# A change to a kernel

A Trainium2 kernel in raw Bass. Each change is traced through the code before it is run; then its result is given, and at the end why.

## The inputs

From the reference program:

~~~python
D_MODEL = 1024
BATCH = 1
SEQ = 512
DEPTH = 1
DEC_BATCH = 8
DEC_SEQ = 4
PAST_LEN = 4096
PAGE_SIZE = 128
MIX_DIM = D_MODEL
CONV_DIM = MIX_DIM // 2
CONV_HEADS = 8
CONV_WIDTH = 3
SSM_DIM = MIX_DIM - CONV_DIM
SSM_GROUP = 16
SSM_GROUPS = SSM_DIM // SSM_GROUP
SSM_STATE = 64
IN_DIM = 3 * CONV_DIM + SSM_DIM
N_EXPERT_GROUPS = 4
EXPERTS_PER_GROUP = 8
N_EXPERTS = N_EXPERT_GROUPS * EXPERTS_PER_GROUP
TOP_K = 2
D_EXPERT = D_MODEL // 4
N_MOD = 6
EPS = 1e-6
DT_MIN = 1e-3
DT_MAX = 1e-1
kernel_name = 'hymba_conv_s5_hmoe_adaln_step'
~~~

The reference program's inputs, by name, type and shape:

~~~text
x_prompt: float32 [1, 512, 1024]
x_sample: float32 [8, 4, 1024]
state_conv: float32 [1, 8, 2, 512]
state_ssm_re: float32 [1, 8, 32, 64]
state_ssm_im: float32 [1, 8, 32, 64]
c_prompt: float32 [1, 1024]
c_sample: float32 [8, 1024]
w_ada: float32 [1, 1024, 6144]
b_ada: float32 [1, 6144]
norm1_g: float32 [1, 1024]
norm2_g: float32 [1, 1024]
w_in: float32 [1, 1024, 2048]
conv_w: float32 [1, 3, 512]
lambda_re: float32 [1, 32, 64]
lambda_im: float32 [1, 32, 64]
log_dt: float32 [1, 32]
ssm_b_re: float32 [1, 32, 64, 16]
ssm_b_im: float32 [1, 32, 64, 16]
ssm_c_re: float32 [1, 32, 16, 64]
ssm_c_im: float32 [1, 32, 16, 64]
ssm_d: float32 [1, 512]
w_glu: float32 [1, 512, 512]
b_glu: float32 [1, 512]
out_norm_conv_g: float32 [1, 512]
out_norm_ssm_g: float32 [1, 512]
w_out: float32 [1, 1024, 1024]
w_router_group: float32 [1, 1024, 4]
b_router_group: float32 [1, 4]
w_router_expert: float32 [1, 4, 1024, 8]
b_router_expert: float32 [1, 4, 8]
w_expert_gate: float32 [1, 32, 1024, 256]
w_expert_up: float32 [1, 32, 1024, 256]
w_expert_down: float32 [1, 32, 256, 1024]
final_norm_g: float32 [1024]
~~~

## The kernel

This version passes the check below. Parts that the changes do not touch are left out, as marked.

~~~python
from contextlib import ExitStack
import math
import concourse.bass as bass
from concourse import mybir
F32 = mybir.dt.float32
BF16 = mybir.dt.bfloat16
I32 = mybir.dt.int32
ALU = mybir.AluOpType
ACT = mybir.ActivationFunctionType
AX_X = mybir.AxisListType.X
P = 128
D = 1024
KT = D // P
NP_TOK, NB, NS = 512, 8, 4
NS_TOK = NB * NS
TOK = NP_TOK + NS_TOK
# ... lines 17 to 21 left out
FT = 4
CH = 8
NC = NP_TOK // CH
YC = NB + NC
UC = YC + NB
GR, GH, ST = 32, 16, 64
# ... lines 28 to 42 left out
STREAM = [("ada", 0, None, "b0", None), ("ada", 1, None, "b1", None), ("ada", 2, None, "h0", None), ("ada", 3, None, "late", None),
          ("in", 0, None, "T", None), ("ada", 4, 0, "h0", ("ada", 2)), ("ada", 4, 1, "h1", ("ada", 2)),
          ("in", 1, None, "b0", ("ada", 0)), ("in", 2, None, "b1", ("ada", 1)), ("ada", 5, 0, "h2", ("S", (1, 3))),
          ("ada", 5, 1, "h0", ("ada", 4)), ("ada", 6, 0, "h1", ("ada", 4)), ("ada", 6, 1, "h2", ("ada", 5)),
          ("ada", 7, 0, "h0", ("ada", 5)), ("ada", 7, 1, "h1", ("ada", 6)), ("ada", 8, 0, "h2", ("ada", 6)),
          ("in", 3, None, "b0", ("zc", (3, 1))), ("ada", 8, 1, "h0", ("ada", 7)), ("ada", 9, 0, "h1", ("ada", 7)),
          ("ada", 9, 1, "h2", ("ada", 8)), ("ada", 10, 0, "h0", ("ada", 8)), ("ada", 10, 1, "h1", ("ada", 9)),
          ("ada", 11, 0, "h2", ("ada", 9)), ("ada", 11, 1, "h0", ("ada", 10)), ("out", 0, None, "b1", ("zv", (3, 1))),
          ("glu", 0, None, "h0", ("ada", 11)), ("out", 1, None, "b0", ("zb", (3, 1)))]
BUFS = ("b0", "b1", "h0", "h1", "h2", "T", "late")
BLOCK_OF = {o[:3]: (o[3], sum(r[3] == o[3] for r in STREAM[:n + 1])) for n, o in enumerate(STREAM)}
ORDER = [4, 0, 1, 2, 3]
OUT_SEQ = ["ms00", "ms01", "mc11", "hT4", "mc20", "rl4", "ms10", "ms11", "mc21", "hT0", "mc30", "rl0", "ms20", "hT1",
           "ms21", "rl1", "mc31", "ms30", "ms31", "hT2", "rl2", "hT3", "rl3"]
def bank_jobs():
    jobs = [("ada", 0, "v")]
    for i in range(4):
        jobs += [("xT", (i, 0), "a"), ("xT", (i, 1), "v")]
    jobs += [("xTs", 0, "v")]
    jobs += [("ada", c, "v") for c in range(1, 4)] + [("modT", 0, "v")]
    jobs += [("zu", (f, h), "a") for f in range(FT) for h in range(2)]
    jobs += [("WT", (r, q), "a") for r in range(2) for q in range(4)]
    jobs += [("U1", (f, h), "a") for f in range(FT) for h in range(2)]
    jobs += [("G", (e, q), "a") for q in range(4) for e in range(2)]
    jobs += [("U2", q, "av"[q % 2]) for q in range(8)]
    jobs += [("S", (r, q), "v") for q in range(4) for r in range(2)]
    for f in range(FT):
        jobs += [("zc", (f, h), "a") for h in range(2)] + [("ada", 4 + f, "a")]
    for f in range(FT):
# ... lines 72 to 78 stand in the diff
    for step in OUT_SEQ:
        kind, i = step[:2], int(step[2])
        if kind == "hT":
            jobs += [("hT", (i, 0), "a"), ("hT", (i, 1), "a")]
        elif kind == "rl":
            jobs += [("rl", i, "v")]
        else:
            jobs += [(kind, (i, int(step[3])), "a" if kind == "mc" else "v")]
    jobs += [("pos", 0, "v")]
    return jobs
JOBS = bank_jobs()
JOB_OF = {(name, key): n for n, (name, key, _) in enumerate(JOBS)}
def emptied(n):
    owner = JOBS[n][2]
    return owner, sum(o == owner for _, _, o in JOBS[:n + 1])
def build(nc, t):
    ctx = ExitStack()
    with ctx:
        def sem(name):
            return ctx.enter_context(nc.semaphore(name))
        arena_start = -(-nc.sbuf_base // 32) * 32
        arena = ctx.enter_context(nc.sbuf_tensor("arena", [P, KB(207.5)], F32))
        banks = [ctx.enter_context(nc.psum_tensor(f"bank{b}", [P, 512], F32)) for b in range(8)]
        def at(k, *shape, rows=P, dt=F32):
            n = 1
            for s in shape:
                n *= s
            words = n if dt != BF16 else (n + 1) // 2
            v = arena[0:rows, KB(k):KB(k) + words]
            if dt != F32:
                v = v.bitcast(dt)
            if len(shape) == 1:
                return v
            names = "abcd"[:len(shape)]
            return v.rearrange(f"p ({' '.join(names)}) -> p {' '.join(names)}",
                               **{names[i]: shape[i] for i in range(1, len(shape))})
        def bc3(v, shape):
            for _ in range(len(shape) - v.ndim):
                v = v.unsqueeze(v.ndim)
            return v.to_broadcast(shape)
        block_buf = {"b0": at(0, KT, 512), "b1": at(16, KT, 512), "h0": at(32, KT, 512), "h1": at(40, FT, 512),
# ... lines 120 to 126 stand in the diff
        rot_a, rot_b = at(48, NJ, NC), at(52, NJ, NC)
        rot_w = [at(56, NJ, NC), at(60, NJ, NC)]
        mod_late = at(133, 8, QC)
# ... lines 130 to 141 stand in the diff
        h2T = [at(105, KT, P), at(109, KT, P)]
        hT = at(116, KT, TOK)
        gates = at(116, 4, D)
        WT = [at(133, NJ, P), at(141, NJ, P)]
        gates_s = at(133, 4, D, rows=NS_TOK)
        CA = [at(149, NJ, CH + 1, GH), at(158, NJ, CH + 1, GH)]
        u_ph = at(167, FT, CH, UC)
        x1 = at(149, 5, D)
        fg = at(169, D)
        par = at(177, 2560)
        u_pk = at(177, GR, UC)
        sg = at(177, FT, TOK)
        mod_first = at(187, 4, QC)
        E = [at(187, NJ, NC), at(191, NJ, NC)]
        yT = at(187, FT, TOK)
        h2 = [at(187, D), at(191, D)]
# ... lines 158 to 164 stand in the diff
        sqc = at(105, FT, TOK)
        ident = at(205, P)
        small = at(205.5, 512)
        fvec = small[:, 0:FT * 7].rearrange("p (f v) -> p f v", v=7)
        one = small[:, 28:29]
        modT = small[:, 32:32 + 2 * KT * ROWS].rearrange("p (m r) -> p m r", r=ROWS)
        cT = small[:, 176:176 + KT * ROWS].rearrange("p (k r) -> p k r", r=ROWS)
        sil_e = small[:, 248:248 + KT * ROWS].rearrange("p (k r) -> p k r", r=ROWS)
        a4 = [small[:, 320:336], small[:, 336:352]]
        r8 = small[:, 352:368]
        st_p = small[:, 432:464].rearrange("p (r j) -> p r j", r=2)
        ms = small[:, 384:389]
        rstd = small[:, 389:394]
# ... lines 178 to 183 stand in the diff
        def par_at(*shape):
            n = math.prod(shape)
            v = par[:, off[0]:off[0] + n]
            off[0] += n
            if len(shape) > 1:
                ax = "abc"[:len(shape)]
# ... lines 190 to 194 left out
        bc = par_at(4, NJ * GH)
        b_in = [bc[:, r, :].rearrange("p (j h) -> p j h", h=GH) for r in range(2)]
        c_in = [bc[:, 2 + r, :].rearrange("p (j h) -> p j h", h=GH) for r in range(2)]
        bb = [par_at(NJ, GH), par_at(NJ, GH)]
        pw = [par_at(NJ, CH + 1), par_at(NJ, CH + 1)]
        dt_, k_, r_, ang, sin_h, den, am1, fr, fi = (par_at(NJ) for _ in range(9))
# ... lines 201 to 231 left out
        xg = [at(105, D), at(109, D)]
        xT = [at(181, KT, ROWS2), at(185, KT, ROWS2)]
        yo = [at(189, D), at(193, D)]
# ... lines 235 to 237 left out
        y01 = [at(8 * i, 2, D) for i in range(5)]
        acc = [at(40 + 4 * i, D) for i in range(5)]
        x2 = [at(60 + 4 * i, D) for i in range(5)]
        junk = at(80, D)
        x1_back = [at(k, D) for k in (116, 120, 124, 133, 137)]
# ... lines 243 to 245 left out
        par_in, conv_in, wr_in, x_again = (sem(n) for n in ("par_in", "conv_in", "wr_in", "x_again"))
# ... lines 247 to 249 left out
        bank_free = {"a": sem("bank_free_act"), "v": sem("bank_free_dve")}
        dchain, achain, pchain = sem("dve_chain"), sem("act_chain"), sem("pool_chain")
        consts, small_set = sem("consts"), sem("small_set")
        silu_e, sil_ready = sem("silu_exp"), sem("sil_ready")
        ss_x, rstd_ready, xn_ready = sem("ss_x"), sem("rstd_ready"), sem("xn_ready")
# ... lines 255 to 267 stand in the diff
        msm_ready, mrstd_ready = sem("msm_ready"), sem("mrstd_ready")
        m4_scaled = sem("m4_scaled")
        x1_ready = sem("x1_ready")
        ss_x1, rstd1_ready, h2_ready = sem("ss_x1"), sem("rstd1_ready"), sem("h2_ready")
        h2_stored = [sem("h2_stored0"), sem("h2_stored1")]
        lg_ready, ex_ready, d_ready, dex_ready = sem("lg_ready"), sem("ex_ready"), sem("d_ready"), sem("dex_ready")
        moe_consts, mask_ready, route_ready = sem("moe_consts"), sem("mask_ready"), sem("route_ready")
        in_full = [[sem(f"in_full{s}_{h}") for h in range(2)] for s in range(NSLOT)]
# ... lines 276 to 292 left out
        mod_d = nc.dram_tensor("mod_rows", [ROWS, 4, D], F32, kind="Internal").ap()
        x1_d = nc.dram_tensor("x1_rows", [TOK, D], F32, kind="Internal").ap()
        h2_d = nc.dram_tensor("h2_rows", [TOK, D], F32, kind="Internal").ap()
        y_d = nc.dram_tensor("expert_rows", [2 * TOK, D], F32, kind="Internal").ap()
        def job(name, key=0):
            return JOB_OF[(name, key)]
        def bank(n):
            return banks[n % 8]
        def wait_full(eng, n):
            eng.wait_ge(bank_full, n + 1)
        def wait_emptied(eng, n):
            owner, count = emptied(n)
            eng.wait_ge(bank_free[owner], count)
        def count(p, c, each=1):
# ... lines 307 to 309 left out
        def arrived(p, k, each=1):
# ... lines 311 to 314 left out
        def _(sp):
            sp.dma_start(cT, t["cT"]).then_inc(c_loaded, 16)
            for dst, src in ((lam, t["lam"]), (bc, t["bc"])):
                sp.dma_start(dst, src).then_inc(par_in, 16)
            sp.dma_start(fvec, t["fvec"]).then_inc(row_in, 16)
            for i, (t0, rows) in enumerate(TILES):
                src = t["x_prompt"][t0:t0 + rows, :] if i < 4 else t["x_sample"]
                sp.dma_start(x_tok[0:rows, i, :], src).then_inc(x_in[i], 16)
            def quarters(dst, row, blocks, done):
                src = row.rearrange("r (c j n) -> r c j n", c=blocks, j=4)
                for j in range(4):
                    sp.dma_start(dst[32 * j:32 * (j + 1), :, :], src[0:1, :, j, :].partition_broadcast(32)).then_inc(done, 16)
            for kind, c, part, b, after in STREAM:
                if after is not None:
                    wait_full(sp, job(*after))
# ... lines 330 to 333 left out
                sp.dma_start(block_buf[b][:, 0:kts, :], src.rearrange("p (k n) -> p k n", k=kts)).then_inc(block_in[b], 16)
# ... lines 335 to 340 left out
            def load(k):
                s = k % NSLOT
                for h in range(2):
                    sp.dma_start(slot[s][h], t["w_exp"][k][:, 2048 * h:2048 * h + 2048].rearrange("p (k n) -> p k n", k=4)
                                 ).then_inc(in_full[s][h], 16)
            def load_down(k):
                s = k % NSLOT
                for h in range(2):
                    a = KT * 512 + D * h
                    sp.dma_start(slot[s][2 + h], t["w_exp"][k][:, a:a + D]).then_inc(down_full[s], 16)
            def load_rest(p):
                for k in range(NSLOT, NE):
                    sp.wait_ge(gu_done, count(p, (k - NSLOT) // 2 + 1))
                    load(k)
                sp.wait_ge(down_done, count(p, PAIRS - 1))
                sp.dma_start(at(116, 2, D), x1_d[0:2 * P, :].rearrange("(i p) d -> p i d", i=2)).then_inc(x1_landed, 16)
                for i, (t0, n) in enumerate(TILES):
                    if i >= 2:
                        sp.dma_start(x1_back[i][0:n, :], x1_d[t0:t0 + n, :]).then_inc(x1_landed, 16)
            wait_full(sp, job("YT", (3, 1)))
            sp.wait_ge(states_ready, 1)
# ... lines 362 to 371 stand in the diff
            sp.wait_ge(x1_stored, 16 * 5)
            load(5)
            load_down(5)
            load_rest(0)
            sp.wait_ge(route_ready, 1)
            passes = sp.value_load(npass[0:1, 0:1], min_val=1, max_val=RANKS)
            with sp.If(passes > 1):
                with sp.Fori(1, passes) as p:
                    sp.wait_ge(pass_open, p + 1)
                    load(0)
                    load_down(0)
                    sp.wait_ge(x1_landed, p * 64)
                    for k in range(1, NSLOT):
                        load(k)
                        load_down(k)
                    load_rest(p)
            def store_y(i):
                t0, n = TILES[i]
                sp.wait_ge(y_ready, i + 1)
                dst = t["y_prompt"][t0:t0 + n, :] if i < 4 else t["y_sample"]
                sp.dma_start(dst, x2[i][0:n, :]).then_inc(y_out, 16)
            sp.dma_start(gates[:, 3, :], mod_d[0:1, 3, :].partition_broadcast(P)).then_inc(gt2_in, 16)
            sp.wait_ge(x1_landed, passes * 64)
            for b in range(NB):
                sp.dma_start(gates_s[NS * b:NS * (b + 1), 3, :],
                             mod_d[1 + b:2 + b, 3, :].partition_broadcast(NS)).then_inc(gt2_in, 16)
            sp.wait_ge(pass_open, passes + 1)
            for i, (t0, n) in enumerate(TILES):
                sp.dma_start(y01[i][0:n], y_d[2 * t0:2 * (t0 + n), :].rearrange("(t k) d -> t k d", k=2)).then_inc(y_in[i], 16)
            for i in range(5):
                store_y(i)
            sp.wait_ge(y_out, 16 * 5)
        @block.gpsimd
        def _(pool):
            def link(ins):
                link.n += 1
                ins.then_inc(pchain, 1)
                pool.wait_ge(pchain, link.n)
            link.n = 0
            def power(out, sums, tmp_, width, done):
                link(pool.tensor_scalar(tmp_, sums, 1.0 / width, EPS, ALU.mult, ALU.add))
                pool.tensor_tensor(out, tmp_, half[0:out.shape[0], 0:out.shape[1]], ALU.pow).then_inc(done, 1)
            link(pool.memset(ident, 0.0))
            pool.affine_select(out=ident, in_=ident, compare_op=ALU.not_equal, fill=1.0, base=0,
                               pattern=[[-1, P]], channel_multiplier=1).then_inc(consts, 1)
            pool.memset(one, 1.0).then_inc(consts, 1)
            pool.memset(small[:, 384:414], 1.0).then_inc(small_set, 1)
            link(pool.memset(half, -0.5))
# ... lines 420 to 433 stand in the diff
            pool.wait_ge(scan_done, 1)
            pool.dma_start(t["o_ssm_p"], small[:, 432:464]).then_inc(state_out, 16)
            pool.wait_ge(cv_ready, 1)
            pool.dma_start(t["o_conv_p"], cv_p[:, :, NP_TOK:NP_TOK + 2]).then_inc(state_out, 16)
            pool.dma_start(t["o_conv_s"], cv_s[:, :, :, NS:NS + 2]).then_inc(state_out, 16)
# ... lines 439 to 445 left out
            flat = gates[:, 0:3, :].rearrange("p v n -> p (v n)")
            flat_s = gates_s[:, 0:3, :].rearrange("p v n -> p (v n)")
            pool.dma_start(flat, rows[0:1, :].partition_broadcast(P)).then_inc(gates_in, 16)
            for b in range(NB):
                pool.dma_start(flat_s[NS * b:NS * (b + 1), :],
# ... lines 451 to 457 stand in the diff
            pool.dma_start(fg, t["final_g"]).then_inc(x_again, 16)
            pool.dma_start(wr, t["w_router"]).then_inc(wr_in, 16)
            pool.dma_start(br, t["b_router"]).then_inc(wr_in, 16)
            wait_full(pool, job("ss", 0))
            link(pool.memset(tri, 1.0))
# ... lines 463 to 470 left out
            pool.sem_inc(moe_consts, 1)
            pool.wait_ge(msm_ready, 1)
            pool.tensor_tensor(rstd_m, ms_m, half, ALU.pow).then_inc(mrstd_ready, 1)
            for p, i in enumerate(ORDER):
                t0, n = TILES[i]
                pool.wait_ge(ss_x1, p + 1)
                power(rstd[0:n, i:i + 1], ms[0:n, i:i + 1], ms[0:n, i:i + 1], D, rstd1_ready)
                pool.wait_ge(h2_ready, p + 1)
                pool.dma_start(h2_d[t0:t0 + n, :], h2[p % 2][0:n, :]).then_inc(h2_stored[p % 2], 16)
                pool.dma_start(x1_d[t0:t0 + n, :], x1[0:n, i, :]).then_inc(x1_stored, 16)
            wait_full(pool, job("rl", ORDER[-1]))
            for b in range(2):
                link(pool.memset(xg[b], 0.0))
            pool.wait_ge(h2_stored[0], 16 * 3)
            pool.wait_ge(h2_stored[1], 16 * 2)
            pool.wait_ge(route_ready, 1)
            passes = pool.value_load(npass[0:1, 0:1], min_val=1, max_val=RANKS)
            def gather(p, c):
# ... lines 489 to 491 left out
                pool.sem_inc(rows_go, 1)
                pool.indirect_dma_start(
                    out=xg[c % 2], out_offset=None, in_=h2_d[:, :],
                    in_offset=bass.IndirectOffsetOnAxis(ap=idx[:, c, 1:2], axis=0),
                    bounds_check=TOK - 1, oob_is_err=False).then_inc(gathered[c % 2], 16)
            def scatter(p, c):
                pool.wait_ge(ya_ready, count(p, c + 1))
                pool.wait_ge(yv_ready, count(p, c + 1))
                pool.sem_inc(rows_go, 1)
                pool.indirect_dma_start(
                    out=y_d[:, :], in_=yo[c % 2], in_offset=None,
                    out_offset=bass.IndirectOffsetOnAxis(ap=idx[:, c, 0:1], axis=0),
                    bounds_check=2 * TOK - 1, oob_is_err=False).then_inc(scattered[c % 2], 16)
# ... lines 505 to 516 left out
        def _(act):
            def link(ins):
                link.n += 1
                ins.then_inc(achain, 1)
                act.wait_ge(achain, link.n)
            link.n = 0
            def done(ins):
                ins.then_inc(bank_free["a"], 1)
# ... lines 525 to 527 left out
            for i, (t0, n) in enumerate(TILES):
# ... lines 529 to 531 left out
                nc.scalar.activation(junk_x[0:n, :], x_tok[0:n, i, :], ACT.Square,
                                     accum_out=ms[0:n, i:i + 1]).then_inc(ss_x, 1)
# ... lines 534 to 576 left out
            wait_emptied(act, job("xTs"))
            for q in range(4):
                for e in range(2):
                    n = job("G", (e, q))
                    wait_full(act, n)
                    done(nc.scalar.activation(g_sb[:, 8 * q + e:8 * q + 8:2, :],
                                              bank(n)[0:GH, :].rearrange("p (j n) -> p j n", j=4), ACT.Copy))
            for q in range(0, 8, 2):
                n = job("U2", q)
                wait_full(act, n)
                done(nc.scalar.activation(u_pk[:, 4 * q:4 * q + 4, :],
                                          bank(n)[:, 0:4 * UC].rearrange("p (g c) -> p g c", g=4), ACT.Copy))
            def ada_late(c):
                n = job("ada", c)
                wait_full(act, n)
                done(nc.scalar.activation(mod_late[:, c - 4, :], bank(n)[:, 0:QC], ACT.Copy))
            act.wait_ge(T_built, 16 * CH)
            for f in range(FT):
                for h in range(2):
                    n = job("zc", (f, h))
                    wait_full(act, n)
                    done(nc.scalar.activation(y_conv[:, f, HTOK * h:HTOK * (h + 1)], bank(n)[:, 0:HTOK], ACT.Copy))
# ... lines 599 to 601 left out
            act.wait_ge(conv_done, 1)
            act.wait_ge(state_out, 16 * 3)
            nc.scalar.activation(sqc, y_conv, ACT.Square).then_inc(sqc_ready, 1)
            for q in range(4):
                for e in range(2):
                    n = job("Y", (q, e))
# ... lines 608 to 616 stand in the diff
                    wait_full(act, n)
                    done(nc.scalar.activation(sg[:, m, HTOK * h:HTOK * (h + 1)], bank(n)[:, 0:HTOK],
                                              ACT.Sigmoid, bias=fvec[:, m, 1:2]))
            act.wait_ge(ysm_ready, 1)
            nc.scalar.activation(sq, sg, ACT.Square).then_inc(sq_ready, 1)
            act.wait_ge(mrstd_ready, 1)
            def conv_half(i, h):
                rows = TILES[i][1]
                n, q = job("mc", (i, h)), 2 * (i + 1) + h
                wait_full(act, n)
                if q >= 4:
                    act.wait_ge(x1_ready, q - 3)
                done(nc.scalar.activation(mix_t[q % 4][0:rows, :], bank(n)[0:rows, :], ACT.Copy,
                                          scale=rstd_m[0:rows, i:i + 1]))
            def turned(i):
                p, rows = ORDER.index(i), TILES[i][1]
                if p >= 2:
                    wait_full(act, job("rl", ORDER[p - 2]))
                for h in range(2):
                    n = job("hT", (i, h))
                    wait_full(act, n)
                    done(nc.scalar.activation(h2T[p % 2][:, 4 * h:4 * h + 4, 0:rows],
                                              bank(n)[:, :].rearrange("p (k n) -> p k n", k=4)[:, :, 0:rows], ACT.Copy))
            def square(i):
                p, rows = ORDER.index(i), TILES[i][1]
# ... lines 642 to 648 stand in the diff
                nc.scalar.activation(mix_t[h][0:NS_TOK, :], bank(job("m4"))[NS_TOK * h:NS_TOK * (h + 1), :], ACT.Copy,
                                     scale=rstd_m[0:NS_TOK, 4:5]).then_inc(m4_scaled, 1)
            conv_half(0, 0)
            conv_half(0, 1)
            conv_half(1, 0)
            square(4)
# ... lines 655 to 676 left out
            def x_half(p, c):
# ... lines 678 to 680 left out
                copy(xT[c % 2][:, 0:4, :].rearrange("p k n -> p (k n)"), banks[0][:, :]).then_inc(xa_ready, 1)
            def silu(p, c):
# ... lines 683 to 685 left out
                nc.scalar.activation(gate_s[c % 2], banks[2 + c % 2][:, 0:DE], ACT.Silu).then_inc(gs_ready, 1)
            def y_half(p, c):
# ... lines 688 to 690 left out
                copy(yo[c % 2][:, 0:512], banks[6][:, :]).then_inc(ya_ready, 1)
            def load_next_down(c):
                for k in (2 * c + NSLOT, 2 * c + 1 + NSLOT):
                    if k < NE:
                        s = k % NSLOT
                        for h in range(2):
                            a = KT * 512 + D * h
                            act.dma_start(slot[s][2 + h], t["w_exp"][k][:, a:a + D]).then_inc(down_full[s], 16)
# ... lines 699 to 707 left out
            for i, (t0, n) in enumerate(TILES):
# ... lines 709 to 711 left out
                nc.scalar.activation(junk[0:n, :], x1_back[i][0:n, :], ACT.Square, accum_out=ms[0:n, i:i + 1]).then_inc(ss_x2, 1)
        @block.vector
        def _(dve):
            V = nc.vector
            def link(ins):
                link.n += 1
                ins.then_inc(dchain, 1)
                dve.wait_ge(dchain, link.n)
            link.n = 0
            def done(ins):
                done.n += 1
                ins.then_inc(bank_free["v"], 1)
                dve.wait_ge(bank_free["v"], done.n)
            done.n = 0
            def tt(out, a, b, op):
                link(V.tensor_tensor(out, a, b, op))
# ... lines 728 to 771 left out
            def ada_rows(c):
# ... lines 773 to 777 left out
                dve.sem_inc(mod_row_ready, 1)
# ... lines 779 to 807 left out
            n = job("xTs")
            wait_full(dve, n)
            hs = hT[:, :, NP_TOK:TOK].rearrange("p k (b s) -> p k b s", s=NS)
            ps = bank(n)[:, 0:KT * NS_TOK].rearrange("p (k b s) -> p k b s", k=KT, b=NB)
            done(V.tensor_tensor(hs, ps, modT[:, KT:2 * KT, 1:ROWS].unsqueeze(3).to_broadcast([P, KT, NB, NS]), ALU.mult))
            tt(hs, hs, modT[:, 0:KT, 1:ROWS].unsqueeze(3).to_broadcast([P, KT, NB, NS]), ALU.add)
            dve.sem_inc(hs_ready, 1)
            tt(den, lr, lr, ALU.mult)
            tt(x_, li, li, ALU.mult)
            tt(den, den, x_, ALU.add)
# ... lines 818 to 820 left out
            tt(fr, fr, den, ALU.mult)
            tt(fi, fi, den, ALU.mult)
            cmul(bb, [bc3(fr, [P, NJ, GH]), bc3(fi, [P, NJ, GH])], b_in, tmp_at(NJ, GH))
            cmul([w for w in w_p],
                 [bc3(pw[r][:, :, CH - 1::-1], [P, NJ, CH, GH]) for r in range(2)],
                 [bb[r].unsqueeze(2).to_broadcast([P, NJ, CH, GH]) for r in range(2)], tmp_at(NJ, CH, GH))
            dve.sem_inc(w_ready, 1)
            cmul(CA, [bc3(pw[r], [P, NJ, CH + 1, GH]) for r in range(2)],
                 [c_in[r].unsqueeze(2).to_broadcast([P, NJ, CH + 1, GH]) for r in range(2)], tmp_at(NJ, CH + 1, GH), neg_im=True)
            dve.sem_inc(ca_ready, 1)
            for q in range(1, 8, 2):
                n = job("U2", q)
                wait_full(dve, n)
                done(V.tensor_copy(u_pk[:, 4 * q:4 * q + 4, :], bank(n)[:, 0:4 * UC].rearrange("p (g c) -> p g c", g=4)))
            for q in range(4):
                for r in range(2):
# ... lines 837 to 842 stand in the diff
                cur = o
            link(V.memset(E[0][:, :, 0:1], 1.0))
            link(V.memset(E[1][:, :, 0:1], 0.0))
            have = 1
            while have < NC:
# ... lines 848 to 854 left out
            tt(r8, mag, mag, ALU.mult)
            tt(r8, r8, r8, ALU.mult)
            tt(r8, r8, r8, ALU.mult)
            Sp = [S[r][:, :, NB:YC] for r in range(2)]
# ... lines 859 to 865 left out
            cmul([X[r][:, :, NB + 1:] for r in range(2)], E, rot_w, rot_b)
            for r in range(2):
                link(V.memset(X[r][:, :, NB:NB + 1], 0.0))
            for r in range(2):
                link(V.tensor_copy(st_p[:, r], X[r][:, :, NB + NC]))
            dve.sem_inc(scan_done, 1)
            dve.wait_ge(T_built, 16 * CH)
# ... lines 873 to 875 left out
            for f in range(FT):
                for h in range(2):
# ... lines 878 to 886 left out
                    done(ins)
            dve.wait_ge(conv_in, 16)
            dve.sem_inc(cv_ready, 1)
            for f in range(FT):
                for out, src in ((y_conv[:, f, 0:NP_TOK], lambda k: cv_p[:, f, k:k + NP_TOK]),
                                 (samples[:, f], lambda k: cv_s[:, f, :, k:k + NS])):
                    ts(out, src(0), fvec[:, f, 4:5], ALU.mult)
                    for k in (1, 2):
                        stt(out, src(k), fvec[:, f, 4 + k:5 + k], out, ALU.mult, ALU.add)
            dve.wait_ge(late_row_in, 16 * 8)
            wait_emptied(dve, job("ada", 11))
            tt(mod_late, mod_late, late_bias, ALU.add)
            stt(mod_late[:, 4:6, :], mod_late[:, 4:6, :], 1.0, g2_q, ALU.add, ALU.mult)
            dve.sem_inc(late_ready, 1)
            for f in range(FT):
                for h in range(2):
                    n = job("zb", (f, h))
                    wait_full(dve, n)
                    cols = slice(HTOK * h, HTOK * (h + 1))
                    done(V.tensor_tensor(y_conv[:, f, cols], bank(n)[:, 0:HTOK], y_conv[:, f, cols], ALU.mult))
            dve.sem_inc(conv_done, 1)
            def sum_squares(v):
                tt(v[:, 0:2, :], v[:, 0:2, :], v[:, 2:4, :], ALU.add)
                tt(v[:, 0, :], v[:, 0, :], v[:, 1, :], ALU.add)
                dve.sem_inc(squares_summed, 1)
            a4b = [bc3(a4[r], [P, NJ, NB]) for r in range(2)]
            cmul([st_s[:, r] for r in range(2)], a4b, [X[r][:, :, 0:NB] for r in range(2)], st_tmp)
            for r in range(2):
                tt(st_s[:, r], st_s[:, r], S[r][:, :, YC:UC], ALU.add)
# ... lines 916 to 935 stand in the diff
                c0 = 5 * which
                ts(ms_m[:, c0:c0 + 4], bank(n)[:, 0:4], 1.0 / (FT * P), ALU.mult, EPS, ALU.add)
                done(V.tensor_scalar(ms_m[0:NS_TOK, c0 + 4:c0 + 5], bank(n)[0:NS_TOK, 4:5], 1.0 / (FT * P), EPS,
                                     ALU.mult, ALU.add))
            mean_squares(0)
            for f in range(FT):
                ts(y_conv[:, f, :], y_conv[:, f, :], fvec[:, f, 2:3], ALU.mult)
            dve.sem_inc(yconv_ready, 1)
            wait_emptied(dve, job("gl", (FT - 1, 1)))
            tt(sg, sg, yT, ALU.mult)
            dve.sem_inc(ysm_ready, 1)
            dve.wait_ge(sq_ready, 1)
            for f in range(FT):
                ts(sg[:, f, :], sg[:, f, :], fvec[:, f, 3:4], ALU.mult)
            dve.sem_inc(ymix_ready, 1)
            sum_squares(sq)
            mean_squares(1)
            dve.sem_inc(msm_ready, 1)
# ... lines 954 to 960 left out
            dve.wait_ge(gates_in, 16 * (1 + NB))
            dve.wait_ge(x_again, 16 * 6)
            dve.wait_ge(wr_in, 32)
            def mixed_in(i):
                p, rows = ORDER.index(i), TILES[i][1]
                gt = gates if i < 4 else gates_s
                for h in range(2):
                    cols = slice(512 * h, 512 * h + 512)
                    m = mix_t[(2 * p + h) % 4][0:rows, :]
                    if i < 4:
                        n = job("ms", (i, h))
                        wait_full(dve, n)
                        wait_emptied(dve, job("mc", (i, h)))
# ... lines 974 to 986 left out
                    V.tensor_tensor(x1[0:rows, i, cols], x1[0:rows, i, cols], m, ALU.add).then_inc(x1_ready, 1)
            def modulated(i):
                p, rows = ORDER.index(i), TILES[i][1]
                gt = gates if i < 4 else gates_s
                if p >= 2:
                    dve.wait_ge(h2_stored[p % 2], 16 * (p // 2))
                    wait_full(dve, job("hT", (ORDER[p - 2], 1)))
# ... lines 994 to 1054 left out
            dve.sem_inc(route_ready, 1)
# ... lines 1056 to 1076 left out
            def x_half(p, c):
# ... lines 1078 to 1080 left out
                V.tensor_copy(xT[c % 2][:, 4:8, :].rearrange("p k n -> p (k n)"), banks[1][:, :]).then_inc(xv_ready, 1)
            def he_out(p, c):
# ... lines 1083 to 1085 left out
                V.tensor_tensor(he[c % 2], gate_s[c % 2], banks[2 + c % 2][:, DE:2 * DE], ALU.mult).then_inc(he_ready, 1)
            def he_turned(p, c):
# ... lines 1088 to 1090 left out
                V.tensor_copy(heT[c % 2].rearrange("p k n -> p (k n)"), banks[4][:, 0:2 * ROWS2]).then_inc(heT_ready, 1)
            def y_half(p, c):
# ... lines 1093 to 1095 left out
                V.tensor_copy(yo[c % 2][:, 512:1024], banks[7][:, :]).then_inc(yv_ready, 1)
            dve.sem_inc(pass_open, 1)
# ... lines 1098 to 1127 left out
            for i in range(5):
                for c in range(2):
                    V.tensor_scalar(dg[i][c], ident, wk[:, i, c:c + 1], None, ALU.mult).then_inc(dg_ready, 1)
            dve.wait_ge(gt2_in, 16 * (1 + NB))
# ... lines 1132 to 1141 left out
            def finish(i):
                rows = TILES[i][1]
                dve.wait_ge(rstd2_ready, i + 1)
                V.scalar_tensor_tensor(out=x2[i][0:rows, :], in0=x1_back[i][0:rows, :], scalar=rstd[0:rows, i:i + 1],
                                       in1=fg[0:rows, :], op0=ALU.mult, op1=ALU.mult).then_inc(y_ready, 1)
# ... lines 1147 to 1152 left out
        def _(pe):
            mm = nc.tensor.matmul
# ... lines 1155 to 1227 left out
            wait_emptied(pe, job("zu", (FT - 1, 1)))
# ... lines 1229 to 1267 left out
            pe.wait_ge(T_built, 16 * CH)
            for q in range(4):
# ... lines 1270 to 1274 left out
                for j in range(4):
                    jj = 4 * q + j
                    for r in range(2):
                        for e, (n, bk) in enumerate(opened):
                            half_p = slice(ST * e, ST * (e + 1))
                            ins = mm(bk[0:YC, P * j:P * (j + 1)], X[r][half_p, jj, 0:YC],
                                     CA[r][half_p, jj, 1:CH + 1, :].rearrange("p d h -> p (d h)"),
# ... lines 1282 to 1285 left out
            for f in range(FT):
                for h in range(2):
                    n, bk = open_job("YT", (f, h))
                    for l in range(4):
                        ins = nc.tensor.transpose(bk[:, YC * l:YC * (l + 1)], y_cm[:, 4 * h + l, 8 * f:8 * f + 8, :].rearrange("p g h -> p (g h)"),
                                                  ident[0:YC, 0:YC])
                    fill(n, ins)
            def squares(which, src):
                n, bk = open_job("ss", which)
                pe.wait_ge(consts, 2)
                for i, (t0, rows) in enumerate(TILES):
                    ins = mm(bk[0:rows, i:i + 1], src[:, 0, t0:t0 + rows], one, start=True, stop=True)
                fill(n, ins)
            pe.wait_ge(squares_summed, 1)
            squares(0, sqc)
            w = block_at("glu")
            for m in range(FT):
                for h in range(2):
                    n, bk = open_job("gl", (m, h))
                    for k in range(FT):
                        pe.wait_ge(gelu_done, k + 1)
                        ins = mm(bk[:, 0:HTOK], w[:, k, P * m:P * (m + 1)], yT[:, k, HTOK * h:HTOK * (h + 1)],
                                 start=(k == 0), stop=(k == FT - 1))
                    fill(n, ins)
            def mixed(name, i, h):
                t0, rows = TILES[i]
                src, k0 = {"mc": (y_conv, 0), "ms": (sg, FT)}[name]
                n, bk = open_job(name, (i, h))
                for k in range(FT):
                    ins = mm(bk[0:rows, :], src[:, k, t0:t0 + rows], wo[h][:, k0 + k, :], start=(k == 0), stop=(k == FT - 1))
# ... lines 1316 to 1318 left out
            for i, h in ((0, 0), (0, 1), (1, 0)):
                mixed("mc", i, h)
# ... lines 1321 to 1323 left out
            def mixed_samples():
                n, bk = open_job("m4")
                for k in range(FT):
                    for g in range(4):
                        src, k0 = ((y_conv, 0), (sg, FT))[g // 2]
                        ins = mm(bk[NS_TOK * g:NS_TOK * (g + 1), :], src[:, k, NP_TOK:TOK], wo[g % 2][:, k0 + k, :],
                                 start=(k == 0), stop=(k == FT - 1))
                fill(n, ins)
            def turn_tokens(i):
                p, rows = ORDER.index(i), TILES[i][1]
                pe.wait_ge(h2_ready, p + 1)
                for h in range(2):
                    n, bk = open_job("hT", (i, h))
                    for k in range(4):
                        kk = 4 * h + k
                        ins = nc.tensor.transpose(bk[:, P * k:P * k + rows], h2[p % 2][0:rows, P * kk:P * (kk + 1)],
                                                  ident[0:rows, 0:rows])
                    fill(n, ins)
            def router(i):
                p, rows = ORDER.index(i), TILES[i][1]
                n, bk = open_job("rl", i)
                wait_emptied(pe, job("hT", (i, 1)))
                pe.wait_ge(wr_in, 32)
                for k in range(KT):
# ... lines 1348 to 1362 stand in the diff
                out = bk[:, NE * i:NE * (i + 1)]
                for j in range(min(i, 4) + 1):
                    own = j == i
                    ins = mm(out, tri if own else ones_b, mask_b[:, j, :], start=(j == 0), stop=(j == min(i, 4)))
            fill(n, ins)
            wait_emptied(pe, job("pos"))
            wait_emptied(pe, job("hT", (3, 1)))
            pe.wait_ge(route_ready, 1)
            passes = pe.value_load(npass[0:1, 0:1], min_val=1, max_val=RANKS)
            def find(p, c):
# ... lines 1373 to 1375 left out
                for i in range(5):
                    for e in range(2):
                        ins = mm(banks[5][CAP * e:CAP * (e + 1), 0:2], onehot[c % 2][:, i, e, :], vtok[:, i, 2 * c + e, :],
                                 start=(i == 0), stop=(i == 4))
                ins.then_inc(idx_done, 1)
            def turn(p, c):
# ... lines 1382 to 1385 left out
                pe.sem_inc(turn_go, 1)
                for h in range(KT):
                    ins = nc.tensor.transpose(banks[h // 4][:, P * (h % 4):P * (h % 4 + 1)], xg[c % 2][:, P * h:P * (h + 1)], ident)
                ins.then_inc(tr_done, 1)
            def gate_up(p, c):
# ... lines 1391 to 1395 left out
                for h in range(2):
# ... lines 1397 to 1399 left out
                    for kk in range(4):
                        for e in range(2):
                            ins = mm(out[CAP * e:CAP * (e + 1), :], x[:, 4 * h + kk, CAP * e:CAP * (e + 1)],
                                     slot[(2 * c + e) % NSLOT][h][:, kk, :],
                                     start=(h == 0 and kk == 0), stop=(h == 1 and kk == 3))
                ins.then_inc(gu_done, 1)
            def turn_he(p, c):
# ... lines 1407 to 1409 left out
                pe.sem_inc(turn_go, 1)
                for h in range(2):
                    ins = nc.tensor.transpose(banks[4][:, ROWS2 * h:ROWS2 * (h + 1)], he[c % 2][:, P * h:P * (h + 1)], ident)
                ins.then_inc(heT_done, 1)
            def down(p, c):
# ... lines 1415 to 1421 left out
                for col in range(2):
                    for h in range(2):
                        for e in range(2):
                            ins = mm(banks[6 + col][CAP * e:CAP * (e + 1), :], heT[c % 2][:, h, CAP * e:CAP * (e + 1)],
                                     slot[(2 * c + e) % NSLOT][2 + h][:, 512 * col:512 * col + 512],
                                     start=(h == 0), stop=(h == 1))
                ins.then_inc(down_done, 1)
            with pe.Fori(0, passes) as p:
# ... lines 1430 to 1435 stand in the diff
                    if c + 1 < PAIRS:
                        turn(p, c + 1)
                    if c + 3 < PAIRS:
# ... lines 1439 to 1444 stand in the diff
                if i == 4:
                    pe.wait_ge(comb_free, 1)
                for c in range(2):
                    for h in range(2):
                        out = banks[(2 * i + h) % 8][0:rows, :] if i < 4 else banks[0][rows * h:rows * (h + 1), :]
                        ins = mm(out, dg[i][c][0:rows, 0:rows], y01[i][0:rows, c, 512 * h:512 * h + 512], start=(c == 0), stop=(c == 1))
                ins.then_inc(comb_full, 1)
OUTS = {"y_prompt": (NP_TOK, D), "y_sample": (NS_TOK, D), "o_conv_p": (P, FT, 2), "o_conv_s": (P, FT, NB, 2),
        "o_ssm_p": (P, 2 * NJ), "o_ssm_s": (P, 2 * NJ * NB)}
def kernel(**inputs):
# ... lines 1455 to 1467 left out
    w_in = x["w_in"][0].reshape(D, 4, 512)[:, [3, 1, 2, 0], :].reshape(D, 4 * 512)
# ... lines 1469 to 1471 left out
    down = x["w_expert_down"][0].reshape(NE, 2, P, D).transpose(0, 2, 1, 3).reshape(NE, P, 2 * D)
# ... lines 1473 to 1514 left out
~~~

## The check

Each version is built for the chip and then run in the instruction-level simulator with its race detector on. The run must end, and the outputs must be finite and agree with the reference within bounds. A version can fail by a data race, a semaphore race, a deadlock, NaN or inf, wrong values, a read of memory that it has not written, or a refusal by the build. The simulator fills memory that was never written with NaN and refuses most reads of bytes that still belong to an earlier tile. The race detector takes semaphore waits and drains, with what follows from them, as order. Queue order serves between TensorE's matmuls and transposes, except in the row-tile case below; on another engine it does not order a compute instruction's write after an earlier compute instruction's read, whatever the distance. It also counts as data races, when nothing orders them, two engines on one PSUM bank and 32-partition quadrant, reads included; two matmuls from different row tiles of one tiling mode into one bank and quadrant; and two Pool instructions in which different Q7 cores both read or both write the same 16 partitions, the cores being counted from each operand's start partition. A wait on an engine's compute instruction covers its earlier compute instructions. Most reads of SBUF or PSUM bytes last written under another tensor's name are refused, padding included.

## Change 1, to the kernel above

~~~diff
--- before.py
+++ after.py
@@ -72,7 +72,7 @@
         jobs += [("zv", (f, h), "v") for h in range(2)] + [("ada", 8 + f, "a")]
     jobs += [("zb", (f, h), "v") for f in range(FT) for h in range(2)]
     jobs += [("Y", (q, e), "a") for q in range(4) for e in range(2)]
-    jobs += [("YT", (f, h), "v") for f in range(FT) for h in range(2)]
+    jobs += [("YT", (f, h), "a") for f in range(FT) for h in range(2)]
     jobs += [("ss", 0, "v")]
     jobs += [("gl", (m, h), "a") for m in range(FT) for h in range(2)]
     jobs += [("mc", (0, 0), "a"), ("mc", (0, 1), "a"), ("mc", (1, 0), "a"), ("ss", 1, "v"), ("m4", 0, "v")]
@@ -120,7 +120,7 @@
                      "h2": at(137, FT, 512), "T": at(80, KT, 512), "late": at(133, KT, 512)}
         def slot_at(k0, k1, k2, k3):
             return [at(k0, 4, 512), at(k1, 4, 512), at(k2, D), at(k3, D)]
-        slot = [slot_at(72, 80, 88, 92), slot_at(48, 56, 64, 68), slot_at(24, 32, 40, 44), slot_at(0, 8, 16, 20),
+        slot = [slot_at(72, 80, 88, 92), slot_at(48, 56, 64, 68), slot_at(32, 40, 24, 28), slot_at(16, 0, 8, 12),
                 slot_at(116, 133, 124, 141), slot_at(149, 157, 165, 177)]
         w_p = [at(48, NJ, CH, GH), at(56, NJ, CH, GH)]
         u_cm = at(48, GR, CH, GH, rows=UC)
@@ -130,12 +130,13 @@
         y_cm = at(48, CH, GR, GH, rows=YC)
         first_bias, g1_q = at(48, 4, QC), at(50, 2, QC)
         X = [at(64, NJ, NB + 1 + NC), at(68.6875, NJ, NB + 1 + NC)]
-        mix_t = [at(40 + 2 * n, 512) for n in range(4)]
+        mix_t = [at(195.5 + 2 * n, 512) for n in range(4)]
         silT = at(73.5, KT, 32)
         late_bias, g2_q = at(74.5, 8, QC), at(78.5, 2, QC)
         T = at(80, GR, CH * GH)
         x_tok = at(96, 5, D)
         g_sb = at(96, GR, CH * GH, rows=GH)
+        skip_t = at(114, GR, GH, rows=GH)
         y_conv = at(96, FT, TOK)
         cv_p = at(105, FT, 2 + NP_TOK)
         cv_s = at(113.125, FT, NB, 2 + NS)
@@ -158,7 +159,7 @@
         def tmp_at(*shape):
             return at(195, *shape)
         st_s, st_tmp = at(132, 2, NJ, NB), at(114, NJ, NB)
-        junk_x, junk_m = at(116, D), at(195.5, D)
+        junk_x = at(116, D)
         w_tmp = at(200, NJ, GH)
         S = [at(195, NJ, UC), at(200, NJ, UC)]
         sq = at(195.5, FT, TOK)
@@ -178,6 +179,7 @@
         ms_m = small[:, 394:404]
         rstd_m = small[:, 404:414]
         half = small[:, 414:424]
+        skip = small[0:GH, 464:464 + GR]
         npass = small[:, 424:425].bitcast(I32)
         cnt = small[:, 425:430]
         off = [0]
@@ -255,13 +257,14 @@
         h_act, h_dve = sem("h_act"), sem("h_dve")
         ang_ready, sin_ready = sem("ang_ready"), sem("sin_ready")
         bbar_ready, w_ready, ca_ready = sem("bbar_ready"), sem("w_ready"), sem("ca_ready")
+        skip_in, g_ready = sem("skip_in"), sem("g_ready")
         T_zero, T_built = sem("T_zero"), sem("T_built")
         scan_done, states_ready, state_out = sem("scan_done"), sem("states_ready"), sem("state_out")
         cv_ready, conv_done = sem("cv_ready"), sem("conv_done")
         mod_row_ready, late_ready = sem("mod_row_ready"), sem("late_ready")
         gt2_in, mod_stored = sem("gt2_in"), sem("mod_stored")
         gates_in = sem("gates_in")
-        yT_ready, gelu_done, ysm_ready = sem("yT_ready"), sem("gelu_done"), sem("ysm_ready")
+        sample_gelu, gelu_done, ysm_ready = sem("sample_gelu"), sem("gelu_done"), sem("ysm_ready")
         sqc_ready, sq_ready, ymix_ready = sem("sqc_ready"), sem("sq_ready"), sem("ymix_ready")
         squares_summed = sem("squares_summed")
         yconv_ready = sem("yconv_ready")
@@ -362,10 +365,13 @@
             for k in (0, 1):
                 load(k)
                 load_down(k)
-            sp.wait_ge(x1_ready, 10)
-            for k in (2, 3):
-                load(k)
-                load_down(k)
+            wait_full(sp, job("gl", (FT - 1, 1)))
+            load(2)
+            wait_full(sp, job("mc", (3, 1)))
+            load(3)
+            wait_full(sp, job("ms", (3, 1)))
+            load_down(2)
+            load_down(3)
             sp.wait_ge(h2_ready, 5)
             load(4)
             load_down(4)
@@ -420,14 +426,15 @@
             pool.memset(u_ph, 0.0).then_inc(consts, 1)
             pool.wait_ge(ss_x, 5)
             power(rstd, ms, rstd, D, rstd_ready)
-            wait_emptied(pool, job("xTs"))
+            wait_full(pool, job("zu", (FT - 1, 1)))
+            pool.dma_start(skip.rearrange("h (f g) -> h f g", f=FT),
+                           t["fvec"].rearrange("(g h) f v -> h f g v", h=GH)[:, :, :, 0]).then_inc(skip_in, 16)
             pool.dma_start(cv_s[:, :, :, 0:2], t["conv_state"]).then_inc(conv_in, 16)
             for r in range(2):
                 pool.dma_start(X[r][:, :, 0:NB], t["h0"][r]).then_inc(h0_in, 16)
-            wait_full(pool, job("zu", (FT - 1, 1)))
             pool.memset(T, 0.0).then_inc(T_zero, 1)
             pool.wait_ge(T_zero, 1)
-            wait_emptied(pool, job("G", (1, 3)))
+            pool.wait_ge(g_ready, 1)
             for l in range(CH):
                 pool.dma_start(T[GH * l:GH * (l + 1), :, GH * l:CH * GH],
                                g_sb[:, :, 0:(CH - l) * GH]).then_inc(T_built, 16)
@@ -451,7 +458,7 @@
                                rows[1 + b:2 + b, :].partition_broadcast(NS)).then_inc(gates_in, 16)
             pool.wait_ge(states_ready, 1)
             pool.dma_start(t["o_ssm_s"], st_s.rearrange("p r j b -> p (r j b)")).then_inc(state_out, 16)
-            pool.wait_ge(yT_ready, FT)
+            pool.wait_ge(gelu_done, FT)
             for i, (t0, n) in enumerate(TILES):
                 src = t["x_prompt"][t0:t0 + n, :] if i < 4 else t["x_sample"]
                 pool.dma_start(x1[0:n, i, :], src).then_inc(x_again, 16)
@@ -608,9 +615,18 @@
                     wait_full(act, n)
                     done(nc.scalar.activation(y_cm[:, :, 8 * q + e:8 * q + 8:2, :].rearrange("p l g h -> p g l h"),
                                               bank(n)[0:YC, :].rearrange("p (g l h) -> p g l h", g=4, l=CH), ACT.Copy))
+            act.wait_ge(states_ready, 1)
             for f in range(FT):
-                act.wait_ge(yT_ready, f + 1)
-                nc.scalar.activation(yT[:, f, :], yT[:, f, :], ACT.Gelu_apprx_tanh).then_inc(gelu_done, 1)
+                for h in range(2):
+                    n = job("YT", (f, h))
+                    wait_full(act, n)
+                    pv = bank(n)[:, 0:4 * YC].rearrange("p (l c) -> p l c", l=4)
+                    if h == 0:
+                        nc.scalar.activation(yT[:, f, NP_TOK:TOK].rearrange("p (b s) -> p s b", s=NS), pv[:, :, 0:NB],
+                                             ACT.Gelu_apprx_tanh).then_inc(sample_gelu, 1)
+                    done(nc.scalar.activation(yT[:, f, 0:NP_TOK].rearrange("p (c l) -> p l c", l=CH)[:, 4 * h:4 * h + 4],
+                                              pv[:, :, NB:YC], ACT.Gelu_apprx_tanh))
+                act.sem_inc(gelu_done, 1)
             for m in range(FT):
                 for h in range(2):
                     n = job("gl", (m, h))
@@ -642,7 +658,10 @@
                 act.wait_ge(x1_ready, 2 * p + 2)
                 if p > 0:
                     act.wait_ge(rstd1_ready, p)
-                nc.scalar.activation(junk_m[0:rows, :], x1[0:rows, i, :], ACT.Square,
+                if p >= 2:
+                    act.wait_ge(h2_stored[p % 2], 16 * (p // 2))
+                    wait_full(act, job("hT", (ORDER[p - 2], 1)))
+                nc.scalar.activation(h2[p % 2][0:rows, :], x1[0:rows, i, :], ACT.Square,
                                      accum_out=ms[0:rows, i:i + 1]).then_inc(ss_x1, 1)
             wait_full(act, job("m4"))
             for h in range(2):
@@ -837,6 +856,12 @@
                     n = job("S", (r, q))
                     wait_full(dve, n)
                     done(V.tensor_copy(S[r][:, 4 * q:4 * q + 4, :], bank(n)[:, 0:4 * UC].rearrange("p (j c) -> p j c", j=4)))
+            dve.wait_ge(skip_in, 16)
+            tt(skip_t, ident[0:GH, 0:GH].unsqueeze(1).to_broadcast([GH, GR, GH]),
+               skip.unsqueeze(2).to_broadcast([GH, GR, GH]), ALU.mult)
+            wait_emptied(dve, job("G", (1, 3)))
+            tt(g_sb[:, :, 0:GH], g_sb[:, :, 0:GH], skip_t, ALU.add)
+            dve.sem_inc(g_ready, 1)
             cur = [cos_a, sin_a]
             for o in (ph[0], ph[1], ph[0]):
                 cmul(o, cur, cur, x_)
@@ -916,20 +941,6 @@
             dve.sem_inc(states_ready, 1)
             dve.wait_ge(sqc_ready, 1)
             sum_squares(sqc)
-            for f in range(FT):
-                for h in range(2):
-                    n = job("YT", (f, h))
-                    wait_full(dve, n)
-                    pv = bank(n)[:, 0:4 * YC].rearrange("p (l c) -> p l c", l=4)
-                    ls = slice(4 * h, 4 * h + 4)
-                    if h == 0:
-                        link(V.scalar_tensor_tensor(
-                            out=yT[:, f, NP_TOK:TOK].rearrange("p (b s) -> p s b", s=NS), in0=u_ph[:, f, 0:NS, 0:NB],
-                            scalar=fvec[:, f, 0:1], in1=pv[:, :, 0:NB], op0=ALU.mult, op1=ALU.add))
-                    done(V.scalar_tensor_tensor(
-                        out=yT[:, f, 0:NP_TOK].rearrange("p (c l) -> p l c", l=CH)[:, ls], in0=u_ph[:, f, ls, NB:YC],
-                        scalar=fvec[:, f, 0:1], in1=pv[:, :, NB:YC], op0=ALU.mult, op1=ALU.add))
-                dve.sem_inc(yT_ready, 1)
             def mean_squares(which):
                 n = job("ss", which)
                 wait_full(dve, n)
@@ -1348,15 +1359,23 @@
                     ins = mm(bk[0:rows, 0:NG + NE], h2T[p % 2][:, k, 0:rows], wr[:, k, :],
                              start=(k == 0), stop=(k == KT - 1))
                 fill(n, ins)
+            def keep_busy(spare, times):
+                pe.wait_ge(x_again, 16 * 6)
+                for _ in range(times):
+                    mm(spare[:, :], ident, fg[:, 0:512], start=True, stop=True)
             mixed_samples()
             for step in OUT_SEQ:
                 kind, i = step[:2], int(step[2])
+                if step == "hT3":
+                    wait_emptied(pe, job("rl", 3) + 2 - 8)
+                    keep_busy(bank(job("rl", 3) + 2), 2)
                 if kind == "hT":
                     turn_tokens(i)
                 elif kind == "rl":
                     router(i)
                 else:
                     mixed(kind, i, int(step[3]))
+            keep_busy(bank(job("rl", 3) + 2), 6)
             pe.wait_ge(mask_ready, 1)
             n, bk = open_job("pos")
             for i in range(6):
@@ -1430,6 +1449,7 @@
                 pe.wait_ge(pass_open, p + 1)
                 for c in range(3):
                     find(p, c)
+                keep_busy(banks[6], 3)
                 turn(p, 0)
                 for c in range(PAIRS):
                     gate_up(p, c)
@@ -1439,6 +1459,7 @@
                         find(p, c + 3)
                     turn_he(p, c)
                     down(p, c)
+            keep_busy(banks[2], 9)
             for i, (t0, rows) in enumerate(TILES):
                 pe.wait_ge(dg_ready, 2 * i + 2)
                 pe.wait_ge(y_in[i], 16)
~~~

### Trace

1. Hunks in order.
- YT jobs change owner from "v" to "a".
- `slot[2]` becomes 32/40/24/28 and `slot[3]` becomes 16/0/8/12.
- `mix_t` moves to 195.5..203.5 KiB; `skip_t` at 114 is new; `junk_m` goes.
- `skip` is `small[0:16, 464:496]`.
- Semaphores `skip_in`, `g_ready` and `sample_gelu` are added, `yT_ready` removed.
- SP loads slots 2 and 3 earlier, on bank-full counts.
- Pool loads `skip` by DMA and waits on `g_ready`, and later on `gelu_done`.
- ACT empties YT with Gelu. Its square writes into `h2[p % 2]`.
- DVE adds the diagonal skip to `g_sb` and loses its YT loop.
- PE gains `keep_busy` on three banks.

2. Job numbers. Up to modT there are 14 jobs, then zu 22, WT 30, U1 38, G 46, U2 54, S 62, zc/ada 74, zv/ada 86, zb 94, Y 102, YT 110, ss0 = 110, gl 111..118. The next five are 119..123 and OUT_SEQ is 124..151. So rl3 = 151 and pos = 152. ACT's order Y, YT, gl matches JOBS. DVE's order zb, ss0, ss1 matches too, and `done.n` follows it.

3. Are slots 2 and 3 loaded too early? `load(2)` writes 32..48. The last user there is glu in `h0`, read by gl, and SP waits for gl (3,1) full; `mix_t` has left 40..48. The output blocks are b1 at 16..32 and b0 at 0..16, 2 KiB per k. The conv k tiles are 16..24 and 0..8, and `load(3)` writes those after mc31, the last mc. The down loads write 24..32 and 8..16 after ms31, the last ms. Bank-full counts rise in PE order, so this closes. Each slot keeps the same total range.

4. `mix_t` at 195.5 lies over `sq` (8.5 KiB, ending at 204). The first ACT write comes after `mrstd_ready`. That follows `msm_ready`, which follows `mean_squares(1)`, so PE has read `sq`. `h2[1]` ends at 195. The router's scratch addresses are left out.

5. Skip arithmetic. Channel f*128 + 16g + h belongs to group 8f+g. The source view `"(g h) f v -> h f g v"` gives [16,4,8], equal to the destination. T row block l takes `g_sb` from lag 0 at column 16l, so a diagonal in `g_sb[:, :, 0:GH]` adds skip*u at lag 0. That is the removed `scalar_tensor_tensor` term, for sample columns 0:8 as well. Both operands of each new DVE op start at partition 0. `skip` ends at word 496 of 512.

6. `skip_t` is 2 KiB, 114..116, over `x_tok` tile 4. DVE already waited for xTs full, so PE's read is past. `cv_s` ends at 113.875. Does DVE see `ident`? PE transposed with it before xTs filled. DVE waits for G (1,3) emptied, adds with a link, then increments `g_ready`; Pool's T DMAs follow. S does not need T, so no cycle appears. The moved conv and h0 DMAs now start later than xTs full.

7. ACT's YT writes. `yT` spans 187..195.5, over E and the first 0.5 KiB of `S[0]`. `act.wait_ge(states_ready, 1)` follows DVE's last reads of both. The sample shapes are [128,4,8] on both sides; the prompt shapes are [128,4,64]. ACT may read PSUM, and 4*72 = 288 words fit a bank.

8. Who tells PE that `yT` has been written? Formerly `nc.scalar.activation(yT[:, f, :], ...).then_inc(gelu_done, 1)` carried the increment on the Gelu itself. Now the activations carry `sample_gelu` and `bank_free["a"]`, and `act.sem_inc(gelu_done, 1)` stands alone. ACT's printed `done` is `ins.then_inc(bank_free["a"], 1)`; DVE's also has `dve.wait_ge(bank_free["v"], done.n)`. Lines 525 to 527 follow ACT's `done` and are left out. No printed ACT line waits for completion.

9. The Trainium skill's page "PSUM — Partial Sum Buffer" says semaphore operations run on the sequencer. It waits only for earlier engine instructions to be dispatched, so an increment on a separate sequencer instruction, with no completion wait or drain before it, does not signal completion. For f = 1, the increment to 2 may land while the Gelu of YT (1,1) still writes `yT[:, 1, :]`.

10. Does another wait cover it? gl (0,0) is job 111, and its bank was last used by 103 = YT (0,1). If the opening waits for that bank to be emptied, f = 0 is covered. The same matmul group reads `yT[:, k, ...]` for k = 1, 2, 3, written by YT jobs 104..109. The only printed wait for those is `pe.wait_ge(gelu_done, k + 1)`. With k = 3 the count 4 follows dispatch of job 109's Gelu. `sample_gelu` has no waiter. The yT accesses by ACT (write) and PE (read) are unordered. DVE's own read of `yT` waits for gl (3,1) emptied and is safe.

11. Other uses of `sem_inc`: `dve.sem_inc(states_ready, 1)` and `dve.sem_inc(conv_done, 1)` follow a `link` or a waiting `done`. The new ACT use has no such wait in print. If the detector counts the standalone increment as an instruction covering ACT's earlier ones, this place closes; that is the main doubt.

12. Pool's `gelu_done` wait guards x1 at 149..169. CA was read by PE before YT filled, and `u_ph` no longer has a late DVE reader.

13. Square into `h2`: for p = 2, 3, 4 the stored counts are 16, 16, 32, and hT of p-2 is full. For p < 2 the `yT` readers ended before `ysm_ready` or gl full. DVE's modulation follows `ss_x1` through Pool. No cycle: hT of p-2 comes before the ms jobs of p in OUT_SEQ.

14. `keep_busy`: job 153 uses bank 1, as does 145 = ms31, whose emptying is waited for. Bank 6 last held hT (3,1) = 150, also waited for. Bank 2 was last read for pair 14, before pair 15's down. `fg` survives at 169..173 because slot 5 skips it. Cross-pass order for bank 6 rests on left-out lines around `pass_open`.

15. Weighing: layout, skip algebra and banks hold in the printed lines. The one open fault is the Gelu hand-off, where PE reads `yT` for k = 1..3 behind a sequencer increment. The expected first failure is a data race on `yT` in gl (0,0). It is uncertain only in how the detector treats `act.sem_inc` and in the three unseen lines.

Verdict before the run: it fails with a data race (chance of passing: 40 in 100).

### Result

The version was refused by the build.

~~~text
ValueError: Your last dimension for in_fvec ap.ap=[[7, 64], [448, 8]] isn't contiguous! This results in O(n) DMAs for 1 element each. Fix or silence with `dma_start(..., allow_slow_non_contiguous=True)` or `with nc.allow_non_contiguous_dma(reason=...)`, which add [1, 1] padding
  line 1522, in kernel: build(nc, t)
  line 410, in build: @block.gpsimd
  line 430, in _: pool.dma_start(skip.rearrange("h (f g) -> h f g", f=FT),
~~~

## Trying a fix

The build refuses the source of the `skip` DMA, `t["fvec"].rearrange("(g h) f v -> h f g v", h=GH)[:, :, :, 0]`, which the change added. A row of `fvec` is FT * 7 = 28 words. Taking v = 0 leaves f at step 7 and h at step 28, which join as `[7, 64]`, and g at 16 * 28 = 448, the `[448, 8]` of the message. No dimension has step 1, so each element is a DMA piece of its own. A repair can move contiguous runs and pick v = 0 on an engine. Whole 28-word rows into 16 partitions need 8 * 28 = 224 words, more than `small` has spare. They fit at 112..112.875, between `g_sb` and `cv_s`, and DVE then gathers them into `skip`. No other printed DMA drops the contiguous dimension.

~~~diff
--- before.py
+++ after.py
@@ -138,4 +138,5 @@
         g_sb = at(96, GR, CH * GH, rows=GH)
         skip_t = at(114, GR, GH, rows=GH)
+        skip_rows = at(112, 8, FT, 7, rows=GH)
         y_conv = at(96, FT, TOK)
         cv_p = at(105, FT, 2 + NP_TOK)
@@ -428,6 +429,5 @@
             power(rstd, ms, rstd, D, rstd_ready)
             wait_full(pool, job("zu", (FT - 1, 1)))
-            pool.dma_start(skip.rearrange("h (f g) -> h f g", f=FT),
-                           t["fvec"].rearrange("(g h) f v -> h f g v", h=GH)[:, :, :, 0]).then_inc(skip_in, 16)
+            pool.dma_start(skip_rows, t["fvec"].rearrange("(g h) f v -> h g f v", h=GH)).then_inc(skip_in, 16)
             pool.dma_start(cv_s[:, :, :, 0:2], t["conv_state"]).then_inc(conv_in, 16)
             for r in range(2):
@@ -858,4 +858,5 @@
                     done(V.tensor_copy(S[r][:, 4 * q:4 * q + 4, :], bank(n)[:, 0:4 * UC].rearrange("p (j c) -> p j c", j=4)))
             dve.wait_ge(skip_in, 16)
+            link(V.tensor_copy(skip.rearrange("h (f g) -> h f g", f=FT), skip_rows[:, :, :, 0].rearrange("h g f -> h f g")))
             tt(skip_t, ident[0:GH, 0:GH].unsqueeze(1).to_broadcast([GH, GR, GH]),
                skip.unsqueeze(2).to_broadcast([GH, GR, GH]), ALU.mult)
~~~

The source now ends in a run of 28 words, so this refusal should go. The new rows lie on `x_tok` tile 4, whose transposes precede zu (3,1), and under the tail of `cv_p`, likely written by DVE after the linked copy. The copy keeps the order f, g of `skip`. The larger risk is a second fault that the build hid: `act.sem_inc(gelu_done, 1)` may not cover the Gelu writes that PE reads, as step 9 holds. That keeps the chance below even. Chance of passing: 45 in 100.

The patched version failed with a data race.

~~~text
RaceCondition: Single-core race (core 0)
READ(arena) without proper synchronization with prior op WRITE(arena) which is Activation instruction #95, but this READ is only synchronized with Activation instructions through #93.
Prior Instruction I-1009 : ACT Activation out=[dt.float32@arena_set+48416:[[53120, 128], [1, 4], [8, 64]]] in=[dt.float32@bank0_set+8:[[512, 128], [72, 4], [1, 64]], 0, 1, 0] func=ActivationFunctionType.Gelu_apprx_tanh  update:S[bank_free_act]++1
Current Instruction I-4139 :  PE Matmult wait:S[gelu_done]>=2 out=[dt.float32@bank7_set:[[512, 128], [1, 272]]] in=[dt.float32@arena_set+48416:[[53120, 128], [1, 272]], dt.float32@arena_set+8704:[[53120, 128], [1, 128]]] start_tensor_calc=False stop_tensor_calc=False tile_size=(128, 128) tile_position=(0, 0) 
~~~

### A second try, on top of the first

The first try closed the build refusal, and the run now shows the fault it hid, the one named in step 9. The prior write starts at word 48416 = 187 * 256 + 544, which is `yT[:, 1, :]`. It reads `bank0` from column 8, so it is the prompt Gelu of YT (1,0), job 104. The read is gl (0,0), job 111 on `bank7`, with k = 1 and `gelu_done` >= 2. ACT is covered only through #93, likely job 103, the earlier user of that bank. `act.sem_inc(gelu_done, 1)` stands alone and completes nothing. ACT has to see its Gelu of YT (f,1) finished before it counts. `wait_emptied(act, n)` ahead of the increment supplies that, covers the earlier Gelu instructions of that f, and serves both users of `gelu_done`, PE and Pool. The other new standalone increment, `dve.sem_inc(g_ready, 1)`, follows a `link`.

~~~diff
--- before.py
+++ after.py
@@ -627,4 +627,5 @@
                     done(nc.scalar.activation(yT[:, f, 0:NP_TOK].rearrange("p (c l) -> p l c", l=CH)[:, 4 * h:4 * h + 4],
                                               pv[:, :, NB:YC], ACT.Gelu_apprx_tanh))
+                wait_emptied(act, n)
                 act.sem_inc(gelu_done, 1)
             for m in range(FT):
~~~

After the inner loop `n` is the job of YT (f,1), and its count in `bank_free["a"]` is reached by ACT's own instructions already issued, so no deadlock can arise. Later increments of that semaphore come after the wait. Counting then follows every write to `yT[:, f, :]`. The remaining risk is a further fault in parts the run had not judged: `mix_t` over left-out router scratch, the square into `h2`, or bank 6 across passes. Chance of passing: 66 in 100.

The patched version passed the check.

The run confirms that `wait_emptied(act, n)` orders the Gelu writes before `gelu_done`; the patched version was not run on a chip. The patch cures the race and keeps the change. It gives up back-to-back issue: ACT now waits for its Gelu after each f. The wait could stand in PE and Pool instead, on YT (k,1) and YT (3,1) emptied. That `#93` is job 103 was a guess ("likely"): it counts back from `#95` over the printed Gelu activations, and it takes the left-out opening of `bank7` to wait until job 103 has emptied that bank.

## Why change 1 failed

The deciding rule for this raw Bass kernel is the builder's, given in its message: the last dimension of a DMA pattern must be contiguous unless the caller opts out. The Trainium skill's page "DMA: Bandwidth & Descriptors" gives the cost behind it, one descriptor per element. Before the change `fvec` was loaded whole. The hidden race follows the rule of step 9. It was absent before, because the Gelu itself carried `gelu_done`.

On a chip. The build refuses this version, so no program exists and nothing reaches a chip.

The trace in hindsight. Step 5 stopped short. Its shapes are right, but it noted that the source view `"(g h) f v -> h f g v"` "gives [16,4,8], equal to the destination", and took equal shapes for a legal transfer. It never wrote down the source steps.

Step 15 was therefore false in calling the Gelu hand-off the one open fault and a data race the expected first failure: a refusal at build comes before any run.

The last sentence of step 8 is too broad. ACT's printed `link` holds `act.wait_ge(achain, link.n)`; what holds is that nothing printed between the Gelu instructions and `act.sem_inc(gelu_done, 1)` waits for their completion.

The race of steps 8 to 10 was real but second in line: it showed once the DMA was repaired. Step 11 left open whether the detector lets a standalone `act.sem_inc(gelu_done, 1)` cover ACT's earlier instructions. The run shows that it does not, and the patched version passes with a completion wait before the increment.

To carry over. When a change adds a DMA whose source is rearranged and then indexed, write out the step of every remaining axis, not only the shape. If the indexing drops the step-1 axis and the last dimension that remains isn't contiguous, in a raw Bass kernel this builder refuses the DMA unless non-contiguous access is explicitly allowed. When an increment moves off the instruction that writes the data onto a standalone `sem_inc`, look for a completion wait or an explicit drain in front of it, or for a wait in each consumer on a semaphore that the writing instruction itself or a later compute instruction of its engine increments.
